# A change to a kernel

A Trainium2 kernel in Tile. Each change is traced through the code before it is run; then its result is given, and at the end why.

## The inputs

From the reference program:

~~~python
D_MODEL = 2048
BATCH = 1
SEQ = 256
DEPTH = 2
MIX_WIDTH = D_MODEL
DN_HEADS = 8
DN_HEAD_DIM = (MIX_WIDTH // 2) // DN_HEADS
DN_WIDTH = DN_HEADS * DN_HEAD_DIM
CONV_K = 4
CHUNK = 64
AT_HEAD_DIM = 64
AT_Q_HEADS = (MIX_WIDTH - DN_WIDTH) // AT_HEAD_DIM
AT_KV_HEADS = 2
AT_WIDTH = AT_Q_HEADS * AT_HEAD_DIM
AT_KV_WIDTH = AT_KV_HEADS * AT_HEAD_DIM
WINDOW = 128
ROPE_THETA = 10000.0
COL_SIZES = (3 * DN_WIDTH, DN_WIDTH, DN_HEADS, DN_HEADS, AT_WIDTH, AT_KV_WIDTH, AT_KV_WIDTH)
IN_COLS = 3 * DN_WIDTH + DN_WIDTH + 2 * DN_HEADS + AT_WIDTH + 2 * AT_KV_WIDTH
FFN_DIM = ((8 * D_MODEL + 3 * 256 - 1) // (3 * 256)) * 256
N_MOD = 6
EPS = 1e-6
kernel_name = "hybrid_deltanet_swa_sink_adaln_block"
_drawn_inputs = setup_inputs
def setup_inputs(seed: int = 0) -> dict:
    key = jax.random.key(seed)
    ks = jax.random.split(key, 20)
    f32 = jnp.float32
    nrm = lambda k, shp, s: jax.random.normal(k, shp, f32) * s
    return {
        "x": nrm(ks[0], (BATCH, SEQ, D_MODEL), 1.0),
        "c": nrm(ks[1], (BATCH, D_MODEL), 1.0),
        "ln_mix": 1.0 + nrm(ks[2], (DEPTH, D_MODEL), 0.02),
        "ln_ffn": 1.0 + nrm(ks[3], (DEPTH, D_MODEL), 0.02),
        "w_ada": nrm(ks[4], (DEPTH, D_MODEL, N_MOD * D_MODEL), D_MODEL ** -0.5),
        "b_ada": nrm(ks[5], (DEPTH, N_MOD * D_MODEL), 0.02),
        "w_in": nrm(ks[6], (DEPTH, D_MODEL, IN_COLS), D_MODEL ** -0.5),
        "dn_conv_w": nrm(ks[7], (DEPTH, CONV_K, 3 * DN_WIDTH), CONV_K ** -0.5),
        "dn_a_log": jnp.log(jax.random.uniform(ks[8], (DEPTH, DN_HEADS), f32, 1.0, 16.0)),
        "dn_dt_bias": jnp.log(jnp.expm1(jax.random.uniform(ks[9], (DEPTH, DN_HEADS), f32, 0.001, 0.1))),
        "dn_norm_w": 1.0 + nrm(ks[10], (DEPTH, DN_HEAD_DIM), 0.02),
        "attn_sinks": nrm(ks[11], (DEPTH, AT_Q_HEADS), 0.5),
        "w_out": nrm(ks[12], (DEPTH, MIX_WIDTH, D_MODEL), MIX_WIDTH ** -0.5),
        "w_gate_up": nrm(ks[13], (DEPTH, D_MODEL, 2 * FFN_DIM), D_MODEL ** -0.5),
        "w_down": nrm(ks[14], (DEPTH, FFN_DIM, D_MODEL), FFN_DIM ** -0.5),
        "ln_final": 1.0 + nrm(ks[15], (D_MODEL,), 0.02),
    }
def setup_inputs(seed=0):
    import zlib
    import numpy as np
    out = dict(_drawn_inputs(seed))
    spreads = {}
    factors = {'ln_mix': 3.748,
     'ln_ffn': 3.098,
     'dn_norm_w': 6.136,
     'attn_sinks': 42.515,
     'ln_final': 7.824}
    for name, (base, spread) in spreads.items():
        noise = np.random.default_rng([zlib.crc32(name.encode()), seed]).standard_normal(out[name].shape)
        drawn = base * np.exp(spread * noise) if base else spread * noise
        out[name] = __import__('jax').numpy.asarray(drawn.astype(out[name].dtype))
    for name, factor in factors.items():
        out[name] = (out[name] * factor).astype(out[name].dtype)
    return out
~~~

## The kernel

This version passes the check below. Parts that the changes do not touch are left out, as marked.

~~~python
import numpy as np
import concourse.bass as bass
import concourse.tile as tile
from concourse import mybir
F32 = mybir.dt.float32
F32R = mybir.dt.float32r
AF = mybir.ActivationFunctionType
ALU = mybir.AluOpType
PSUM = bass.MemoryType.PSUM
D, T, L, H, NH, FT = 2048, 256, 2, 8, 16, 44
KT = D // 128
NF, NB = 11, 4
EPS = 1e-6
LEVELS = (1, 2, 4, 8, 16, 32, 64)
NEG = -1e30
class Cols:
    def __init__(self):
        self.n, self.at = 0, {}
    def add(self, name, n):
        self.at[name] = (self.n, n)
        self.n += n
CONST = Cols()
for _n, _w in (("ident", 128), ("triX", 256), ("ls", 128), ("amask", 256), ("ev", 1), ("cos", 256), ("sin", 256)):
    CONST.add(_n, _w)
for _b in LEVELS:
    CONST.add(f"m{_b}", 128 // _b)
PAR = Cols()
PAR.add("ln_final", 16)
for _l in range(L):
    for _n, _w in (("ln_mix", 16), ("ln_ffn", 16), ("conv", 96), ("norm_w", 1), ("sink", 16), ("a_log", 8), ("dt", 8)):
        PAR.add(f"{_n}{_l}", _w)
def constants():
    p = np.arange(128)[:, None]
    j = np.arange(128)[None, :]
    out = {"ident": p == j, "triX": np.concatenate([j >= p, np.ones((128, 128))], 1), "ls": p > j}
    own = np.where(j <= p, 0.0, NEG)
    out["amask"] = np.concatenate([np.where(j > p, 0.0, NEG), own], 1)
    out["ev"] = -1.0 * (p % 2 == 0)
    inv = 10000.0 ** (-np.arange(32, dtype=np.float32) * np.float32(2.0) / np.float32(64))
    ang = np.arange(T, dtype=np.float32)[None, :] * inv.astype(np.float32)[np.arange(128) % 32][:, None]
    out["cos"] = np.cos(ang.astype(np.float64))
    out["sin"] = np.sin(ang.astype(np.float64)) * np.where(p % 64 < 32, -1.0, 1.0)
    for b in LEVELS:
        n = np.arange(128 // b)[None, :] % (64 // b)
        out[f"m{b}"] = -1.0 * ((p // (2 * b) == n) & ((p // b) % 2 == 1))
    return np.concatenate([np.asarray(out[k], np.float32) for k in CONST.at], 1)
class Build:
    def __init__(self, tc, sb, ps):
        self.tc, self.nc, self.sb, self.ps = tc, tc.nc, sb, ps
        self.k = 0
    def t(self, tag, shape, dt=F32, bufs=None):
        self.k += 1
        return self.sb.tile(shape, dt, tag=tag, name=f"{tag}_{self.k}", bufs=bufs)
    def big(self):
        self.k += 1
        return self.ps.tile([128, 512], F32, tag="pm", name=f"pm_{self.k}", bufs=3)
    def small(self):
        self.k += 1
        return self.ps.tile([128, 512], F32, tag="psm", name=f"psm_{self.k}", bufs=5)
P_, V_ = "P", "V"
class Steps:
    def __init__(self):
        self.live = []
    def add(self, gen, phase=V_, wait=1):
        item = [gen, phase, wait]
        self.live.append(item)
        return item
    def run(self, phase):
        for item in list(self.live):
# ... lines 70 to 76 left out
            except StopIteration:
                self.live.remove(item)
                continue
            item[1], item[2] = r if isinstance(r, tuple) else (r, 0)
    def tick(self, between=None):
        self.run(P_)
        if between:
            between()
        self.run(V_)
    def drain(self):
        while self.live:
            self.tick()
class Weights:
    AHEAD, SPLIT = 6, 2
    def __init__(self, b):
        self.b, self.units, self.got = b, [], {}
        self.loaded = self.used = 0
    def add(self, src, n):
        self.units.append((src, n))
    def load(self, upto):
        b = self.b
        while self.loaded < min(upto, len(self.units)):
            src, n = self.units[self.loaded]
            w = b.t("w", [128, 1024], bufs=4)
            b.nc.sync.dma_start(out=w[:, : n * 128], in_=src)
            self.got[self.loaded] = [w, []]
            self.loaded += 1
    def split(self, u, part):
        if u >= len(self.units):
            return
        self.load(u + 1)
        b, n = self.b, self.units[u][1]
        w, parts = self.got[u]
        if len(parts) > part:
            return
        lo, hi = 4 * part, min(n, 4 * part + 4)
        if hi <= lo:
            return
        wh = b.t("wh", [128, 4, 128], F32R, bufs=8)
        wl = b.t("wl", [128, 4, 128], F32R, bufs=8)
        wv = w[:, lo * 128 : hi * 128].rearrange("p (k c) -> p k c", c=128)
        b.nc.scalar.copy(out=wh[:, : hi - lo, :], in_=wv)
        b.nc.vector.tensor_tensor(
            out=wl[:, : hi - lo, :], in0=wv, in1=wh[:, : hi - lo, :].bitcast(F32), op=ALU.subtract
        )
        parts.append((wh, wl))
    def pair(self, u, k):
        wh, wl = self.got[u][1][k // 4]
        return wh[:, k % 4, :], wl[:, k % 4, :]
def trunk(tc, xT, bada, crow, par, con, w_in, w_ba, w_ada, w_out, w_gu, w_dn, out):
    nc = tc.nc
    with (
        tc.tile_pool(name="sb", bufs=1) as sb,
        tc.tile_pool(name="ps", bufs=1, space=PSUM) as ps,
        tc.manual_schedule(),
    ):
        b = Build(tc, sb, ps)
        S = Steps()
        pr = b.t("par", [128, PAR.n])
        cn = b.t("con", [128, CONST.n])
        x = b.t("x", [128, KT, T])
        cs = b.t("cs", [128, D])
        mod = b.t("mod", [128, L, 96])
        nc.sync.dma_start(out=cs, in_=crow)
        nc.sync.dma_start(out=mod, in_=bada)
        nc.sync.dma_start(out=pr, in_=par)
        nc.sync.dma_start(out=x[:, 0:8, :], in_=xT[:, 0:8, :])
        nc.sync.dma_start(out=x[:, 8:16, :], in_=xT[:, 8:16, :])
        nc.sync.dma_start(out=cn, in_=con)
        def P(name, lo=0, hi=None):
            a, n = PAR.at[name]
            return pr[:, a + lo : a + (n if hi is None else hi)]
        def C(name):
            a, n = CONST.at[name]
            return cn[:, a : a + n]
        ident, triX, ls = C("ident"), C("triX"), C("ls")
        tri, ones = triX[:, 0:128], triX[:, 128:256]
        one = ones[:, 0:1]
        half_c = b.t("halfc", [128, 2, 2])
        nc.vector.memset(half_c[:, 0, :], 0.5)
        nc.vector.memset(half_c[:, 1, :], -0.5)
        W = Weights(b)
        for l in range(L):
            for i in range(42):
                for u in range(2):
                    W.add(w_in[l, i][:, u * 1024 : u * 1024 + 1024], 8)
            for half in range(2):
                for c in range(KT):
                    W.add(w_out[l, half, c // 2][:, (c % 2) * 1024 : (c % 2) * 1024 + 1024], 8)
            for nb in range(NB):
                for f in range(NF):
                    for g in range(2):
                        for u in range(2):
                            W.add(w_gu[l, nb * NF + f, g][:, u * 1024 : u * 1024 + 1024], 8)
                for k in range(KT):
                    W.add(w_dn[l, nb, k][:, 0:768], 6)
                    W.add(w_dn[l, nb, k][:, 768:1408], 5)
        per_layer = len(W.units) // L
        for i in range(4):
            cv = cs[:, i * 512 : i * 512 + 512]
            th = b.t("kq", [128, 512], bufs=2)
            nc.scalar.activation(out=th, in_=cv, func=AF.Tanh, scale=0.5)
            nc.vector.tensor_scalar(out=th, in0=th, scalar1=0.5, scalar2=0.5, op0=ALU.mult, op1=ALU.add)
            nc.vector.tensor_tensor(out=cv, in0=th, in1=cv, op=ALU.mult)
        class Ada:
            def __init__(self):
                self.todo = [
                    (l, m, k, i) for l in range(L) for m in (1, 0, 2, 4, 3, 5) for k in range(KT) for i in range(2)
                ]
                self.pos = {it: n for n, it in enumerate(self.todo)}
                self.nload = self.ndone = 0
                self.tiles = {}
                e = lambda l, u: l * per_layer + u - 8
                self.due = [(64, 0), (160, e(0, 116)), (192, e(0, 160)), (352, e(1, 0)), (384, e(1, 160))]
            def want(self, u):
                lo_n, lo_u = self.due[0]
                for n, uu in self.due[1:]:
                    if u < uu:
                        return lo_n + int((n - lo_n) * (u - lo_u) / (uu - lo_u) + 0.999)
                    lo_n, lo_u = n, uu
                return lo_n
            def load(self, tag="wada", unit=0):
                l, m, k, i = self.todo[self.nload]
                w = b.t(tag, [128, 1024], bufs=4 if tag == "w" else 3)
                nc.sync.dma_start(out=w, in_=w_ada[l, m, k][:, i * 1024 : i * 1024 + 1024])
                self.tiles[self.nload] = (w, unit)
                self.nload += 1
            def compute(self, eng):
                l, m, k, i = self.todo[self.ndone]
                w, _ = self.tiles.pop(self.ndone)
                self.ndone += 1
                if i == 0:
                    self.part = b.t("n2", [128, 2], bufs=4)
                part = self.part
                ci, pi = cs[:, i * 1024 : i * 1024 + 1024], part[:, i : i + 1]
                if eng == "dve":
                    nc.vector.tensor_tensor_reduce(
                        out=w, in0=w, in1=ci, scale=1.0, scalar=0.0, op0=ALU.mult, op1=ALU.add, accum_out=pi
                    )
                else:
                    nc.gpsimd.tensor_tensor(out=w, in0=w, in1=ci, op=ALU.mult)
                    yield V_, 3
                    nc.scalar.activation(out=w, in_=w, func=AF.Copy, accum_out=pi)
                    yield V_, 1
                if i == 1:
                    at = m * 16 + k
                    nc.vector.scalar_tensor_tensor(
                        out=mod[:, l, at : at + 1], in0=part[:, 0:1], scalar=part[:, 1:2],
                        in1=mod[:, l, at : at + 1], op0=ALU.add, op1=ALU.add,
                    )
            def through(self, l, m):
                last = self.pos[l, m, KT - 1, 1]
                while self.ndone <= last:
                    if self.nload == self.ndone:
                        self.load()
                    for _ in self.compute("dve"):
                        pass
            def unit(self, u, t, ffn):
                if t == 0:
                    n = min(self.want(u + 3), len(self.todo))
                    while self.nload < n and self.nload - self.ndone < 3:
                        self.load(unit=u)
                elif t == 2 and self.nload > self.ndone and self.tiles[self.ndone][1] <= u - 2:
                    S.add(self.compute("dve" if ffn and (self.ndone // 2) % 2 else "pool"), wait=0)
        ada = Ada()
        phase = {"ffn": False}
        def M(l, m, lo=0, hi=16):
            return mod[:, l, m * 16 + lo : m * 16 + hi]
        def mm3(q, wp, a, first, last):
            wh, wl = wp
            nc.tensor.matmul(q, wh, a[:, 0, :], start=first, stop=False)
            nc.tensor.matmul(q, wh, a[:, 1, :], start=False, stop=False)
            nc.tensor.matmul(q, wl, a[:, 0, :], start=False, stop=last)
        def gemm(acts):
            q = b.big()[:, 0:T]
            n, done = len(acts), 0
            while done < n:
                u = W.used
                m = W.units[u][1]
                W.split(u, 0)
                W.split(u, 1)
                for t in range((m + 1) // 2):
                    ada.unit(u, t, phase["ffn"])
                    if t == 2:
                        W.load(u + W.AHEAD + 1)
                    S.tick((lambda: W.split(u + W.SPLIT, t // 2)) if t in (0, 2) else None)
                    for k in range(2 * t, min(m, 2 * t + 2)):
                        while acts[done + k] is None:
                            S.tick()
                        mm3(q, W.pair(u, k), acts[done + k], done + k == 0, done + k == n - 1)
                W.got.pop(u)
                W.used += 1
                done += m
            return q
        def gemm_pair(make):
            qs = [b.big()[:, 0:T] for _ in range(2)]
            u = W.used
            for k, a in enumerate(make()):
                for i in range(2):
                    mm3(qs[i], W.pair(u + 2 * i + k // 8, k % 8), a, k == 0, k == KT - 1)
                if k % 4 == 3:
                    W.split(u + 4 + k // 8, k // 4 % 2)
                    W.load(u + 4 + k // 4)
            for v in range(4):
                W.got.pop(u + v)
            W.used += 4
            W.load(W.used + W.AHEAD)
            return qs
        def act_tile():
            return b.t("act", [128, 2, T], F32R, bufs=31)
        def split_act(src, outs, at):
            a = act_tile()
            nc.scalar.copy(out=a[:, 0, :], in_=src)
            yield V_
            nc.vector.tensor_tensor(out=a[:, 1, :], in0=src, in1=a[:, 0, :].bitcast(F32), op=ALU.subtract)
            outs[at] = a
        def power(out, in_, which):
            nc.gpsimd.tensor_tensor(out=out, in0=in_, in1=half_c[:, which, :], op=ALU.pow)
        sums = {}
        def square_in(key, k):
            sq = b.t("th", [128, T], bufs=2)
            nc.scalar.activation(out=sq, in_=x[:, k, :], func=AF.Square)
            yield V_
            if k == 0:
                sums[key] = b.t("sacc", [128, T], bufs=1)
                nc.vector.tensor_copy(out=sums[key], in_=sq)
            else:
                nc.vector.tensor_tensor(out=sums[key], in0=sums[key], in1=sq, op=ALU.add)
        def rms(key):
            s = sums[key]
            q = b.small()
            for tb in range(2):
                nc.tensor.matmul(q[:, tb : tb + 1], s[:, tb * 128 : (tb + 1) * 128], one, start=True, stop=True)
            m = b.t("n2", [128, 2], bufs=4)
            nc.vector.tensor_scalar(out=m, in0=q[:, 0:2], scalar1=1.0 / D, scalar2=EPS, op0=ALU.mult, op1=ALU.add)
            r = b.t("n2r", [128, 2], bufs=2)
            power(r, m, 1)
            dg = b.t("do", [128, 2, 128], bufs=2)
            for tb in range(2):
                nc.vector.tensor_scalar(out=dg[:, tb, :], in0=ident, scalar1=r[:, tb : tb + 1], scalar2=None, op0=ALU.mult)
            q2 = b.small()
            nc.tensor.matmul(q2[:, 0:T], ones, dg.rearrange("p a c -> p (a c)"), start=True, stop=True)
            rb = b.t("ry", [128, T], bufs=2)
            nc.scalar.copy(out=rb, in_=q2[:, 0:T])
            return rb
        def normed(key, ln, l, sh, sc):
            S.drain()
            g = b.t("gain", [128, 16], bufs=2)
            nc.vector.scalar_tensor_tensor(out=g, in0=M(l, sc), scalar=1.0, in1=ln, op0=ALU.add, op1=ALU.mult)
            rb = rms(key)
            for v in range(4):
                for part in range(2):
                    W.split(W.used + v, part)
            hs = []
            def make():
                for k in range(KT):
                    y = b.t("th", [128, T], bufs=2)
                    nc.vector.scalar_tensor_tensor(
                        out=y, in0=x[:, k, :], scalar=g[:, k : k + 1], in1=rb, op0=ALU.mult, op1=ALU.mult
                    )
                    a = act_tile()
                    s1 = M(l, sh, k, k + 1)
                    nc.scalar.activation(out=a[:, 0, :], in_=y, func=AF.Identity, bias=s1)
                    nc.vector.scalar_tensor_tensor(
                        out=a[:, 1, :], in0=y, scalar=s1, in1=a[:, 0, :].bitcast(F32), op0=ALU.add, op1=ALU.subtract
                    )
                    hs.append(a)
                    yield a
            return hs, make
        def add_x(q, gt, k, key=None):
            nc.vector.scalar_tensor_tensor(
                out=x[:, k, :], in0=q, scalar=gt[:, k : k + 1], in1=x[:, k, :], op0=ALU.mult, op1=ALU.add
            )
            if key:
                yield V_
                yield from square_in(key, k)
        def betas(l, hs, got):
            w = b.t("cv", [128, 16, 16], bufs=4)
            nc.sync.dma_start(out=w, in_=w_ba[l])
            yield V_, 5
            ws = b.t("kq", [128, 16, 2, 16], F32R, bufs=2)
            nc.scalar.copy(out=ws[:, :, 0, :], in_=w)
            yield V_
            nc.vector.tensor_tensor(out=ws[:, :, 1, :], in0=w, in1=ws[:, :, 0, :].bitcast(F32), op=ALU.subtract)
            ba = b.t("ba", [128, 2, 16], bufs=1)
            for tb in range(2):
                yield P_
                q = b.small()
                for k in range(KT):
                    at = slice(tb * 128, (tb + 1) * 128)
                    nc.tensor.matmul(
                        q[:, 0:32], hs[k][:, 0, at], ws[:, k, :, :].rearrange("p a c -> p (a c)"), start=k == 0, stop=False
                    )
                    nc.tensor.matmul(q[:, 0:16], hs[k][:, 1, at], ws[:, k, 0, :], start=False, stop=k == KT - 1)
                yield V_
                lo = b.t("balo", [128, 16], bufs=1)
                nc.scalar.copy(out=lo, in_=q[:, 16:32])
                yield V_
                nc.vector.tensor_tensor(out=ba[:, tb, :], in0=q[:, 0:16], in1=lo, op=ALU.add)
            yield V_
            beta = b.t("beta", [128, 2, 8], bufs=2)
            nc.scalar.activation(out=beta, in_=ba[:, :, 0:8], func=AF.Tanh, scale=0.5)
            na = b.t("nega", [128, 8], bufs=1)
            nc.scalar.activation(out=na, in_=P(f"a_log{l}"), func=AF.Exp)
            v, u, s, s2, y = (b.t(n, [128, 2, 8], bufs=1) for n in ("sp_v", "sp_u", "sp_s", "sp_s2", "sp_y"))
            for tb in range(2):
                nc.vector.tensor_tensor(out=v[:, tb, :], in0=ba[:, tb, 8:16], in1=P(f"dt{l}"), op=ALU.add)
            nc.vector.scalar_tensor_tensor(out=u, in0=v, scalar=-1.0, in1=v, op0=ALU.mult, op1=ALU.max)
            yield V_
            nc.scalar.activation(out=u, in_=u, func=AF.Exp, scale=-1.0)
            nc.vector.tensor_scalar(out=beta, in0=beta, scalar1=0.5, scalar2=0.5, op0=ALU.mult, op1=ALU.add)
            nc.vector.tensor_scalar(out=na, in0=na, scalar1=-1.0, scalar2=None, op0=ALU.mult)
            yield V_
            nc.vector.tensor_scalar(out=s, in0=u, scalar1=2.0, scalar2=None, op0=ALU.add)
            nc.vector.reciprocal(out=s, in_=s)
            nc.vector.tensor_tensor(out=s, in0=s, in1=u, op=ALU.mult)
            nc.vector.tensor_tensor(out=s2, in0=s, in1=s, op=ALU.mult)
            nc.vector.tensor_scalar(out=y, in0=s2, scalar1=2.0 / 15, scalar2=2.0 / 13, op0=ALU.mult, op1=ALU.add)
            for n in (11, 9, 7, 5, 3, 1):
                nc.vector.tensor_tensor(out=y, in0=y, in1=s2, op=ALU.mult)
                nc.vector.tensor_scalar(out=y, in0=y, scalar1=2.0 / n, scalar2=None, op0=ALU.add)
                if n in (9, 5):
                    yield V_
            nc.vector.tensor_tensor(out=y, in0=y, in1=s, op=ALU.mult)
            g = b.t("g", [128, 2, 8], bufs=2)
            nc.vector.scalar_tensor_tensor(out=g, in0=v, scalar=0.0, in1=y, op0=ALU.max, op1=ALU.add)
            for tb in range(2):
                nc.vector.tensor_tensor(out=g[:, tb, :], in0=g[:, tb, :], in1=na, op=ALU.mult)
            got += [beta, g]
        def rope(q, res):
            xs = b.t("cv", [128, T], bufs=4)
            y = b.t("ry", [128, T], bufs=2)
            for i in range(4):
                nc.scalar.copy(out=xs[i * 32 : i * 32 + 32, :], in_=q[(i ^ 1) * 32 : (i ^ 1) * 32 + 32, :])
                if i == 1:
                    yield V_
            yield V_, 1
            nc.vector.tensor_tensor(out=y, in0=q, in1=C("cos"), op=ALU.mult)
            nc.gpsimd.tensor_tensor(out=xs, in0=xs, in1=C("sin"), op=ALU.mult)
            yield V_, 1
            nc.vector.tensor_tensor(out=y, in0=y, in1=xs, op=ALU.add)
            res.append(y)
        def kv_heads(l, qk, qv, got):
            vT = b.t("cv", [128, T], bufs=4)
            nc.scalar.copy(out=vT, in_=qv)
            res = []
            yield from rope(qk, res)
            k = res[0]
            yield P_
            v = b.t("av", [128, 2, 128], bufs=1)
            q = b.small()
            for tb in range(2):
                nc.tensor.transpose(q[:, tb * 128 : tb * 128 + 128], vT[:, tb * 128 : tb * 128 + 128], ident)
            yield V_
            kks = []
            for n in range(2):
                kk = b.t("ak", [128, T], bufs=2)
                for hh in range(2):
                    nc.scalar.copy(out=kk[hh * 64 : hh * 64 + 64, :], in_=k[n * 64 : n * 64 + 64, :])
                kks.append(kk)
            nc.vector.tensor_copy(out=v.rearrange("p a c -> p (a c)"), in_=q[:, 0:256])
            ns = b.t("nsink", [128, 16], bufs=2)
            nc.vector.tensor_scalar(out=ns, in0=P(f"sink{l}"), scalar1=-1.0, scalar2=None, op0=ALU.mult)
            got += kks + [v, ns]
        SPANS = ((0, 0, 128), (1, 128, 384))
        def attention(l, j, q, kv, outs):
            res = []
            yield from rope(q, res)
            while len(kv) < 4 or (j and outs[j - 1] is None):
                yield P_
            yield P_, 1
            q = res[0]
            kk, v, ns = kv[j // 4], kv[2], kv[3]
            vh = v[:, :, (j // 4) * 64 : (j // 4) * 64 + 64]
            rd = b.t("ard", [128, 2, 2], bufs=2)
            ss, sms = [b.small() for _ in range(2)], []
            for lo, hi, k0, k1 in ((0, 128, 0, 128), (128, 384, 0, 256)):
                for hh in range(2):
# ... lines 455 to 457 left out
            for hh in range(2):
# ... lines 459 to 462 left out
                for tb, lo, hi in SPANS:
                    ma = C("amask")[:, 128:256] if tb == 0 else C("amask")
                    nc.vector.tensor_tensor_reduce(
                        out=sm[:, lo:hi], in0=s[:, lo:hi], in1=ma, scale=1.0, scalar=-3e38,
# ... lines 467 to 522 left out
        def twice_silu(out, y):
            th = b.t("th", [128, T], bufs=2)
            nc.scalar.activation(out=th, in_=y, func=AF.Tanh, scale=0.5)
            yield V_
            nc.vector.scalar_tensor_tensor(out=out, in0=th, scalar=1.0, in1=y, op0=ALU.add, op1=ALU.mult)
        def conv_silu(l, out, q, ct, st, name):
            cw = P(f"conv{l}", ct * 4, ct * 4 + 4)
            y = b.t("cv", [128, T], bufs=4)
            nc.scalar.activation(out=y, in_=q, func=AF.Copy, scale=cw[:, 3:4])
            yield V_
            for d in (1, 2, 3):
                nc.vector.scalar_tensor_tensor(
                    out=y[:, d:], in0=q[:, : T - d], scalar=cw[:, 3 - d : 4 - d], in1=y[:, d:], op0=ALU.mult, op1=ALU.add
                )
                if d == 2:
                    yield V_
            yield V_
            yield from twice_silu(out, y)
            st[name] = out
        def gate(q, st):
            z = b.t("z", [128, T], bufs=2)
            yield from twice_silu(z, q)
            st["z"] = z
        def pairs(ap, s):
            return ap.rearrange("p (m two b) -> p m two b", two=2, b=s)
        ytl = {}
# ... lines 549 to 551 left out
        def delta(l, h, st, outs):
# ... lines 553 to 564 left out
            E = b.t("w3", [128, 384], bufs=5)
# ... lines 566 to 595 left out
            B = b.t("B", [128, 2, 384], bufs=2)
# ... lines 597 to 605 left out
            MT = B[:, 0, :]
            U = b.t("U", [128, 256], bufs=2)
# ... lines 608 to 611 left out
            for s in LEVELS:
                yield P_, 1
                Y = ytl[s]
# ... lines 615 to 676 left out
                if s == 8:
                    V = b.t("V", [128, 2, 128], bufs=2)
                    for tb in range(2):
                        nc.scalar.activation(
                            out=V[:, tb, :], in_=qv[:, tb * 128 : tb * 128 + 128], func=AF.Copy,
                            scale=rk[:, tb : tb + 1],
                        )
                    sq = b.t("cv", [128, T], bufs=4)
                    nc.scalar.activation(out=sq, in_=kq[:, 1, :], func=AF.Square)
                if s == 16:
                    qn = b.t("qn", [128, 2], bufs=2)
# ... lines 688 to 691 left out
            yield P_, 1
            q1 = b.small()
            nc.tensor.matmul(q1[:, 0:128], U[:, 0:128], V[:, 0, :], start=True, stop=True)
            yield V_
            nc.scalar.copy(out=y[:, 0, :], in_=q1[:, 0:128])
            yield P_, 1
            q1 = b.small()
            nc.tensor.matmul(q1[:, 0:128], MT[:, 128:256], y[:, 0, :], start=True, stop=True)
            yield V_
            nc.vector.tensor_tensor(out=V[:, 1, :], in0=V[:, 1, :], in1=q1[:, 0:128], op=ALU.subtract)
            yield P_, 1
            q2 = b.small()
            nc.tensor.matmul(q2[:, 0:128], U[:, 128:256], V[:, 1, :], start=True, stop=True)
            yield V_
            nc.scalar.copy(out=y[:, 1, :], in_=q2[:, 0:128])
            yield P_, 1
            I = B[:, 1, :]
            qo = b.small()
            nc.tensor.matmul(qo[:, 0:128], I[:, 0:128], y[:, 0, :], start=True, stop=True)
            nc.tensor.matmul(qo[:, 128:256], I[:, 128:256], y[:, 0, :], start=True, stop=False)
# ... lines 712 to 714 left out
            for tb in range(2):
                junk = b.t("junk", [128, 128], bufs=2)
                nc.scalar.activation(
                    out=junk, in_=qo[:, tb * 128 : tb * 128 + 128], func=AF.Square, accum_out=so[:, tb : tb + 1]
                )
            yield V_
# ... lines 721 to 725 left out
            for tb in range(2):
                nc.scalar.activation(
                    out=o[:, tb, :], in_=qo[:, tb * 128 : tb * 128 + 128], func=AF.Copy, scale=f[:, tb : tb + 1]
                )
            yield P_, 1
            while "z" not in st or (h == H - 1 and "end" not in st):
                yield P_
            qt = b.small()
            for tb in range(2):
                nc.tensor.transpose(qt[:, tb * 128 : tb * 128 + 128], o[:, tb, :], ident)
            yield V_
            y2 = b.t("dn", [128, T], bufs=2)
            nc.vector.scalar_tensor_tensor(
                out=y2, in0=qt[:, 0:T], scalar=nw[l], in1=st["z"], op0=ALU.mult, op1=ALU.mult
            )
            yield V_
            yield from split_act(y2, outs, h)
        def swiglu(qg, qu, mids, f):
            sg = b.t("th", [128, T], bufs=2)
            nc.scalar.activation(out=sg, in_=qg, func=AF.Silu)
            yield V_
            md = b.t("dn", [128, T], bufs=2)
            nc.vector.tensor_tensor(out=md, in0=qu, in1=sg, op=ALU.mult)
            yield V_
            yield from split_act(md, mids, f)
        nw = []
        for l in range(L):
            t_ = b.t(f"nw{l}", [128, 1])
            nc.vector.tensor_scalar(out=t_, in0=P(f"norm_w{l}"), scalar1=0.5, scalar2=None, op0=ALU.mult)
            nw.append(t_)
        for n in range(6):
            ada.load("wada" if n % 2 else "w")
        for k in range(KT):
            for _ in square_in("m0", k):
                pass
        for n in range(64):
            for _ in ada.compute("dve"):
                pass
            if ada.nload < 64:
                ada.load("wada" if ada.nload % 2 else "w")
        W.load(4)
        for l in range(L):
            phase["ffn"] = False
            ada.through(l, 0)
            hs, make = normed(f"m{l}", P(f"ln_mix{l}"), l, 0, 1)
            qk, qv = gemm_pair(make)
            kv, bgs = [], []
            S.add(kv_heads(l, qk, qv, kv))
            S.add(betas(l, hs, bgs))
            at_out, dn_out = [None] * 8, [None] * 8
            for h in range(H):
                S.add(attention(l, h, gemm(hs), kv, at_out))
                while h > 1 and dn_out[h - 2] is None:
                    S.tick()
                kq = b.t("kq", [128, 2, T], bufs=2)
                st = {"kq": kq, "bg": bgs}
                S.add(conv_silu(l, kq[:, 0, :], gemm(hs), 8 + h, st, "k"))
                S.add(delta(l, h, st, dn_out))
                S.add(conv_silu(l, kq[:, 1, :], gemm(hs), h, st, "q"))
                vT = b.t("cv", [128, T], bufs=4)
                S.add(conv_silu(l, vT, gemm(hs), 16 + h, st, "v"))
                S.add(gate(gemm(hs), st))
            st["end"] = True
            ada.through(l, 2)
            for k in range(KT):
                S.add(add_x(gemm(at_out), M(l, 2), k))
            for k in range(KT):
                S.add(add_x(gemm(dn_out), M(l, 2), k, f"f{l}"))
            ada.through(l, 3)
            hs, make = normed(f"f{l}", P(f"ln_ffn{l}"), l, 3, 4)
            phase["ffn"] = True
            for nb in range(NB):
                mids = [None] * NF
                for f in range(NF):
                    qs = gemm_pair(make) if nb == f == 0 else [gemm(hs) for _ in range(2)]
                    S.add(swiglu(*qs, mids, f))
                if nb == 0:
                    ada.through(l, 5)
                for k in range(KT):
                    S.add(add_x(gemm(mids), M(l, 5), k, f"m{l + 1}" if nb == NB - 1 else None))
        S.drain()
        rb = rms(f"m{L}")
        for k in range(KT):
            y = b.t("th", [128, T], bufs=2)
            nc.vector.scalar_tensor_tensor(
                out=y, in0=x[:, k, :], scalar=P("ln_final", k, k + 1), in1=rb, op0=ALU.mult, op1=ALU.mult
            )
            nc.sync.dma_start(out=out[k], in_=y)
def kernel(**inputs):
    import concourse.bacc as bacc
    from concourse.bass_utils import run_bass_kernel_spmd
    a = {k: np.asarray(v) for k, v in inputs.items()}
    cc = np.ascontiguousarray
    def col(v):
        return v.reshape(-1, 128).T
    def row(v):
        return np.broadcast_to(v[None, :], (128, v.size))
    pars = {"ln_final": col(a["ln_final"])}
    for l in range(L):
        pars[f"ln_mix{l}"] = col(a["ln_mix"][l])
        pars[f"ln_ffn{l}"] = col(a["ln_ffn"][l])
        pars[f"conv{l}"] = a["dn_conv_w"][l].reshape(4, 24, 128).transpose(2, 1, 0).reshape(128, 96)
        pars[f"norm_w{l}"] = a["dn_norm_w"][l][:, None]
        pars[f"sink{l}"] = row(a["attn_sinks"][l])
        pars[f"a_log{l}"] = row(a["dn_a_log"][l])
        pars[f"dt{l}"] = row(a["dn_dt_bias"][l])
    order = [5136, 5264]
    for h in range(H):
        order += [4112 + 128 * h, 1024 + 128 * h, 128 * h, 2048 + 128 * h, 3072 + 128 * h]
    w_in = a["w_in"].reshape(L, KT, 128, -1)
    ins = {
        "xT": cc(a["x"][0].T.reshape(KT, 128, T).transpose(1, 0, 2)),
        "bada": cc(a["b_ada"].reshape(L, 96, 128).transpose(2, 0, 1)),
        "crow": cc(row(a["c"][0])),
        "par": cc(np.concatenate([pars[k] for k in PAR.at], 1)),
        "con": constants(),
        "w_in": cc(np.stack([w_in[..., c : c + 128] for c in order], 1).transpose(0, 1, 3, 2, 4)).reshape(L, 42, 128, 2048),
        "w_ba": cc(w_in[..., 4096:4112].transpose(0, 2, 1, 3)),
        "w_ada": cc(a["w_ada"].reshape(L, D, 6, KT, 128).transpose(0, 2, 3, 4, 1)),
        "w_out": cc(
            a["w_out"].reshape(L, 2, 8, 128, 8, 2, 128)[:, ::-1].transpose(0, 1, 4, 3, 5, 2, 6)
        ).reshape(L, 2, 8, 128, 2048),
        "w_gu": cc(a["w_gate_up"].reshape(L, KT, 128, 2, FT, 128).transpose(0, 4, 3, 2, 1, 5)).reshape(L, FT, 2, 128, 2048),
        "w_dn": cc(a["w_down"].reshape(L, NB, NF, 128, KT, 128).transpose(0, 1, 4, 3, 2, 5)).reshape(
            L, NB, KT, 128, NF * 128
        ),
    }
    nc = bacc.Bacc("TRN2", target_bir_lowering=False, num_devices=1)
    args = [nc.dram_tensor(n, v.shape, mybir.dt.from_np(v.dtype), kind="ExternalInput").ap() for n, v in ins.items()]
    args.append(nc.dram_tensor("out", (KT, 128, T), F32, kind="ExternalOutput").ap())
    with tile.TileContext(nc) as tc:
        trunk(tc, *args)
    r = run_bass_kernel_spmd(nc, [ins], core_ids=[0])
    y = np.asarray(r.results[0]["out"]).reshape(D, T)
    return cc(y.T)[None]
~~~

## The check

Each version is built for the chip and then run in the instruction-level simulator with its race detector on. The run must end, and the outputs must be finite and agree with the reference within bounds. A version can fail by a data race, a semaphore race, a deadlock, NaN or inf, wrong values, a read of memory that it has not written, or a refusal by the build. The simulator fills memory that was never written with NaN and refuses most reads of bytes that still belong to an earlier tile. Tile gives a tile its slot at its first write; tiles of one tag take their slots in the order in which the code first writes them, while other ready work may be reordered; a deadlock over slots is found when the kernel is built.

## Change 1, to the kernel above

~~~diff
--- before.py
+++ after.py
@@ -93,6 +93,14 @@
         self.loaded = self.used = 0
     def add(self, src, n):
         self.units.append((src, n))
+    def tile(self, src):
+        for u in range(2):
+            self.add(src[:, u * 1024 : u * 1024 + 1024], 8)
+    def quad(self, srcs):
+        srcs = list(srcs)
+        for u in range(2):
+            for src in srcs:
+                self.add(src[:, u * 1024 : u * 1024 + 1024], 8)
     def load(self, upto):
         b = self.b
         while self.loaded < min(upto, len(self.units)):
@@ -157,17 +165,17 @@
         nc.vector.memset(half_c[:, 1, :], -0.5)
         W = Weights(b)
         for l in range(L):
-            for i in range(42):
-                for u in range(2):
-                    W.add(w_in[l, i][:, u * 1024 : u * 1024 + 1024], 8)
+            W.quad(w_in[l, i] for i in range(4))
+            for i in range(4, 42):
+                W.tile(w_in[l, i])
             for half in range(2):
                 for c in range(KT):
                     W.add(w_out[l, half, c // 2][:, (c % 2) * 1024 : (c % 2) * 1024 + 1024], 8)
+            W.quad(w_gu[l, f, g] for f in range(2) for g in range(2))
             for nb in range(NB):
-                for f in range(NF):
+                for f in range(2 if nb == 0 else 0, NF):
                     for g in range(2):
-                        for u in range(2):
-                            W.add(w_gu[l, nb * NF + f, g][:, u * 1024 : u * 1024 + 1024], 8)
+                        W.tile(w_gu[l, nb * NF + f, g])
                 for k in range(KT):
                     W.add(w_dn[l, nb, k][:, 0:768], 6)
                     W.add(w_dn[l, nb, k][:, 768:1408], 5)
@@ -187,7 +195,9 @@
                 self.nload = self.ndone = 0
                 self.tiles = {}
                 e = lambda l, u: l * per_layer + u - 8
-                self.due = [(64, 0), (160, e(0, 116)), (192, e(0, 160)), (352, e(1, 0)), (384, e(1, 160))]
+                self.due = [
+                    (64, 0), (160, e(0, 116)), (192, e(0, 160)), (304, e(1, 0)), (352, e(1, 116)), (384, e(1, 160))
+                ]
             def want(self, u):
                 lo_n, lo_u = self.due[0]
                 for n, uu in self.due[1:]:
@@ -268,20 +278,26 @@
                 W.used += 1
                 done += m
             return q
-        def gemm_pair(make):
-            qs = [b.big()[:, 0:T] for _ in range(2)]
+        def gemm_quad(make):
+            qs = [b.big() if i < 2 else b.small() for i in range(4)]
             u = W.used
             for k, a in enumerate(make()):
-                for i in range(2):
-                    mm3(qs[i], W.pair(u + 2 * i + k // 8, k % 8), a, k == 0, k == KT - 1)
-                if k % 4 == 3:
-                    W.split(u + 4 + k // 8, k // 4 % 2)
-                    W.load(u + 4 + k // 4)
-            for v in range(4):
-                W.got.pop(u + v)
-            W.used += 4
+                for i in range(4):
+                    v = u + 4 * (k // 8) + i
+                    W.split(v, k % 8 // 4)
+                    mm3(qs[i][:, 0:T], W.pair(v, k % 8), a, k == 0, k == KT - 1)
+                    if k % 4 == 3 and k < KT - 1:
+                        W.split(v + 4 * (k // 4 % 2), (k // 4 + 1) % 2)
+                if k == 4:
+                    W.load(u + 8)
+                if k % 8 == 7:
+                    for i in range(4):
+                        W.got.pop(u + 4 * (k // 8) + i)
+                if k > 8 and k % 2:
+                    W.load(u + 8 + (k - 7) // 2)
+            W.used += 8
             W.load(W.used + W.AHEAD)
-            return qs
+            return [q[:, 0:T] for q in qs]
         def act_tile():
             return b.t("act", [128, 2, T], F32R, bufs=31)
         def split_act(src, outs, at):
@@ -312,8 +328,10 @@
             r = b.t("n2r", [128, 2], bufs=2)
             power(r, m, 1)
             dg = b.t("do", [128, 2, 128], bufs=2)
-            for tb in range(2):
-                nc.vector.tensor_scalar(out=dg[:, tb, :], in0=ident, scalar1=r[:, tb : tb + 1], scalar2=None, op0=ALU.mult)
+            nc.vector.tensor_tensor(
+                out=dg, in0=ident.unsqueeze(1).to_broadcast([128, 2, 128]),
+                in1=r.unsqueeze(2).to_broadcast([128, 2, 128]), op=ALU.mult,
+            )
             q2 = b.small()
             nc.tensor.matmul(q2[:, 0:T], ones, dg.rearrange("p a c -> p (a c)"), start=True, stop=True)
             rb = b.t("ry", [128, T], bufs=2)
@@ -323,22 +341,27 @@
             S.drain()
             g = b.t("gain", [128, 16], bufs=2)
             nc.vector.scalar_tensor_tensor(out=g, in0=M(l, sc), scalar=1.0, in1=ln, op0=ALU.add, op1=ALU.mult)
+            for v in (2, 3):
+                W.split(W.used + v, 0)
             rb = rms(key)
-            for v in range(4):
-                for part in range(2):
-                    W.split(W.used + v, part)
             hs = []
             def make():
-                for k in range(KT):
-                    y = b.t("th", [128, T], bufs=2)
+                ys = []
+                def scaled(k):
+                    y = b.t("cv", [128, T], bufs=4)
                     nc.vector.scalar_tensor_tensor(
                         out=y, in0=x[:, k, :], scalar=g[:, k : k + 1], in1=rb, op0=ALU.mult, op1=ALU.mult
                     )
+                    ys.append(y)
+                scaled(0)
+                for k in range(KT):
+                    if k < KT - 1:
+                        scaled(k + 1)
                     a = act_tile()
                     s1 = M(l, sh, k, k + 1)
-                    nc.scalar.activation(out=a[:, 0, :], in_=y, func=AF.Identity, bias=s1)
+                    nc.scalar.activation(out=a[:, 0, :], in_=ys[k], func=AF.Identity, bias=s1)
                     nc.vector.scalar_tensor_tensor(
-                        out=a[:, 1, :], in0=y, scalar=s1, in1=a[:, 0, :].bitcast(F32), op0=ALU.add, op1=ALU.subtract
+                        out=a[:, 1, :], in0=ys[k], scalar=s1, in1=a[:, 0, :].bitcast(F32), op0=ALU.add, op1=ALU.subtract
                     )
                     hs.append(a)
                     yield a
@@ -350,14 +373,10 @@
             if key:
                 yield V_
                 yield from square_in(key, k)
-        def betas(l, hs, got):
-            w = b.t("cv", [128, 16, 16], bufs=4)
-            nc.sync.dma_start(out=w, in_=w_ba[l])
-            yield V_, 5
-            ws = b.t("kq", [128, 16, 2, 16], F32R, bufs=2)
-            nc.scalar.copy(out=ws[:, :, 0, :], in_=w)
-            yield V_
-            nc.vector.tensor_tensor(out=ws[:, :, 1, :], in0=w, in1=ws[:, :, 0, :].bitcast(F32), op=ALU.subtract)
+            if key == f"m{L}":
+                yield V_
+                nc.scalar.activation(out=x[:, k, :], in_=x[:, k, :], func=AF.Copy, scale=P("ln_final", k, k + 1))
+        def betas(l, hs, ws, got):
             ba = b.t("ba", [128, 2, 16], bufs=1)
             for tb in range(2):
                 yield P_
@@ -768,18 +787,23 @@
             phase["ffn"] = False
             ada.through(l, 0)
             hs, make = normed(f"m{l}", P(f"ln_mix{l}"), l, 0, 1)
-            qk, qv = gemm_pair(make)
+            wba = b.t("cv", [128, 16, 16], bufs=4)
+            nc.sync.dma_start(out=wba, in_=w_ba[l])
+            qk, qv, qq, qk0 = gemm_quad(make)
             kv, bgs = [], []
+            ws = b.t("kq", [128, 16, 2, 16], F32R, bufs=2)
+            nc.scalar.copy(out=ws[:, :, 0, :], in_=wba)
+            nc.vector.tensor_tensor(out=ws[:, :, 1, :], in0=wba, in1=ws[:, :, 0, :].bitcast(F32), op=ALU.subtract)
             S.add(kv_heads(l, qk, qv, kv))
-            S.add(betas(l, hs, bgs))
+            S.add(betas(l, hs, ws, bgs))
             at_out, dn_out = [None] * 8, [None] * 8
             for h in range(H):
-                S.add(attention(l, h, gemm(hs), kv, at_out))
+                S.add(attention(l, h, gemm(hs) if h else qq, kv, at_out))
                 while h > 1 and dn_out[h - 2] is None:
                     S.tick()
                 kq = b.t("kq", [128, 2, T], bufs=2)
                 st = {"kq": kq, "bg": bgs}
-                S.add(conv_silu(l, kq[:, 0, :], gemm(hs), 8 + h, st, "k"))
+                S.add(conv_silu(l, kq[:, 0, :], gemm(hs) if h else qk0, 8 + h, st, "k"))
                 S.add(delta(l, h, st, dn_out))
                 S.add(conv_silu(l, kq[:, 1, :], gemm(hs), h, st, "q"))
                 vT = b.t("cv", [128, T], bufs=4)
@@ -796,21 +820,22 @@
             phase["ffn"] = True
             for nb in range(NB):
                 mids = [None] * NF
-                for f in range(NF):
-                    qs = gemm_pair(make) if nb == f == 0 else [gemm(hs) for _ in range(2)]
-                    S.add(swiglu(*qs, mids, f))
+                if nb == 0:
+                    qs = gemm_quad(make)
+                    for f in range(2):
+                        S.add(swiglu(*qs[2 * f : 2 * f + 2], mids, f))
+                for f in range(0 if nb else 2, NF):
+                    S.add(swiglu(gemm(hs), gemm(hs), mids, f))
                 if nb == 0:
                     ada.through(l, 5)
                 for k in range(KT):
                     S.add(add_x(gemm(mids), M(l, 5), k, f"m{l + 1}" if nb == NB - 1 else None))
         S.drain()
-        rb = rms(f"m{L}")
-        for k in range(KT):
-            y = b.t("th", [128, T], bufs=2)
-            nc.vector.scalar_tensor_tensor(
-                out=y, in0=x[:, k, :], scalar=P("ln_final", k, k + 1), in1=rb, op0=ALU.mult, op1=ALU.mult
-            )
-            nc.sync.dma_start(out=out[k], in_=y)
+        rb = rms(f"m{L}").unsqueeze(1).to_broadcast([128, 2, T])
+        for i, k in enumerate(range(0, KT, 2)):
+            eng = nc.gpsimd if i in (2, 5) else nc.vector
+            eng.tensor_tensor(out=x[:, k : k + 2, :], in0=x[:, k : k + 2, :], in1=rb, op=ALU.mult)
+            nc.sync.dma_start(out=out[:, k : k + 2, :], in_=x[:, k : k + 2, :])
 def kernel(**inputs):
     import concourse.bacc as bacc
     from concourse.bass_utils import run_bass_kernel_spmd
@@ -852,9 +877,9 @@
     }
     nc = bacc.Bacc("TRN2", target_bir_lowering=False, num_devices=1)
     args = [nc.dram_tensor(n, v.shape, mybir.dt.from_np(v.dtype), kind="ExternalInput").ap() for n, v in ins.items()]
-    args.append(nc.dram_tensor("out", (KT, 128, T), F32, kind="ExternalOutput").ap())
+    args.append(nc.dram_tensor("out", (128, KT, T), F32, kind="ExternalOutput").ap())
     with tile.TileContext(nc) as tc:
         trunk(tc, *args)
     r = run_bass_kernel_spmd(nc, [ins], core_ids=[0])
-    y = np.asarray(r.results[0]["out"]).reshape(D, T)
+    y = np.asarray(r.results[0]["out"]).transpose(1, 0, 2).reshape(D, T)
     return cc(y.T)[None]
~~~

### Trace

**Step 1. Hunks.**
- `Weights.tile`, `Weights.quad`: unit order. For four tiles, first halves come first, then second halves.
- Unit list: `w_in` 0..3 and `w_gu` f 0..1 become quads; the rest follows as tiles.
- `ada.due`: a new point list, with 304 at e(1,0) and 352 at e(1,116).
- `gemm_quad`: two `pm` and two `psm` banks, 8 units, new `split`/`load` points on tags `w`, `wh`, `wl`.
- `rms`: one broadcast `tensor_tensor` fills `dg`.
- `normed`: early splits of units 2 and 3 part 0; `y` moves from `th` to `cv`, one ahead.
- `add_x`: in-place `ln_final` scale for key `m2`.
- `betas`: takes `ws`; the load goes to `wba` (`cv`) before the quad, `ws` (`kq`) after it.
- Layer loops: `qq` and `qk0` serve head 0; FFN f 0..1 come from the quad.
- Final: `x` times `rb`, Pool for i = 2 and 5, `out` becomes (128, KT, T), host transpose.

**Step 2. Does unit order match use?** Mix quad units u+0..3 are columns 0..1023 of `w_in` 0..3, and u+4..7 are their second halves. The loop takes `v = u + 4 * (k // 8) + i`: k=0 gives u+i, k=7 u+i, k=8 and k=15 u+4+i, with `k % 8` inside. That is right. `order` gives 5136 (k), 5264 (v), 4112 (head 0 query), 1024 (head 0 delta k), which matches `qk, qv, qq, qk0`. Next come 0, 2048, 3072, which match q, v, gate. In the FFN, (f0,g0), (f0,g1), (f1,g0), (f1,g1) match `qs[2*f : 2*f+2]`; `range(2 if nb == 0 else 0, NF)` matches the consumer loop. Python evaluates `gemm(hs), gemm(hs)` left to right, gate first. Unit count is still 84+32+304 = 420.

**Step 3. Are parts split before use and in order?** Entry after a gemm: units u and u+1 are fully split, and `normed` adds (u+2,0), (u+3,0): 6 of 8 `wh`. At layer 0, only (2,0), (3,0) exist, and k=0 adds (0,0), (1,0). k=3 calls `W.split(v + 0, 1)`, giving 8 tiles. k=7 calls `W.split(v + 4, 0)`: four new tiles take the slots of the first parts, last read by matmuls of k=3. k=11 calls `W.split(v, 1)` on u+4+i, taking slots freed by k=7. Part 0 always precedes part 1, so `parts` indices hold. `pop` at k=7 removes u..u+3, and k=8 addresses u+4 onward.

**Step 4. Can the `w` slots (4) lock?** Entry after a gemm: loaded to u+6 exclusive; u+2..u+5 hold four slots. k=3 finishes u+2 and u+3, and k=4 loads u+6, u+7. k=9 issues the load of u+8 while u+4..u+7 hold slots; k=11 splits those, and nothing between needs the sync queue. k=15 reaches u+12 exclusive, then `W.load(W.used + W.AHEAD)` adds two DMAs that wait for slots. The next gemm splits its unit at once, then u'+2, then u'+1; that frees three. A `wada` load behind them is computed two units later at the earliest, after those splits. Layer 0 starts with four units, all split by k=3. No cycle.

**Step 5. Does `wba` held in `cv` block the `y` ring?** `wba` takes one of four slots and is read only after the quad; 16 `y` tiles share three. `scaled(k+1)` precedes reads of `ys[k]`, so two are live. A strict ring would make y3 wait for `wba`. Is it one? In the passing kernel FFN `hs` (16 `act` tiles) lives through all `nb` while 44 `mids` pass through 31 slots. That is impossible in a strict ring, and slots come from a free pool. Closed.

**Step 6. `cv`, `ry`, `kq` after the quad.** The first ticks can hold the `vT` of `kv_heads`, its `xs`, the attention `xs`, and the conv `y`: four. `wba`'s two reads are already issued. The next conv `y` comes after a gemm of 8 ticks, when the rope and conv tiles are done. `ry` holds the two rope results; `rb` was last read at k=15. `kq` holds `ws` then `kq` of head 0; head 1 writes its own only after three more gemms, and the `ws` matmuls run early. Parts of `delta` are left out; nothing there is assumed.

**Step 7. PSUM.** `rms` uses two `psm` banks, both read before the quad outputs need more than five. `qq` is last read at rope's `mult`, `qk0` at d=3, a few ticks in; beside them `betas` holds one. `pm` has qk, qv and the next gemm's bank; `kv_heads` frees them inside that gemm, and `swiglu` likewise. Each quad group has its own bank, so `start` clears no other group.

**Step 8. `ada` timing: can `through` meet a pending Pool compute with half a pair missing?** Quads skip 8 units. Layer 0 mix: loads start at u=8, the first compute at u=10, then one per unit: item 159 at u=105, before `through(0, 3)` at 116; item 95 at u=41, before 84. FFN: from about u=126, item 191 near u=157, and it ends before 160. Layer 1: `due` gives 304 by e(1,0), where item 255 is needed; 352 by u=528, where 351 is needed at 536; 383 is computed near u=571, needed at 580. No forced remainder overlaps an unfinished pair.

**Step 9. `rms` broadcast.** `ident.unsqueeze(1)` repeats over the middle dim and `r.unsqueeze(2)` over the last: dg[p,tb,c] = ident[p,c]·r[p,tb], the same values. Both inputs are in SBUF at partition 0, so the Vector engine page's warning in the Trainium skill on two SBUF inputs in different quadrants does not apply.

**Step 10. `betas`.** `ws[:,:,0]` and `ws[:,:,1]` are written in full before `S.add`; the PE reads wait on both. `ba`, `lo` and `got` are unchanged.

**Step 11. `add_x` tail.** For `m2` the Square reads x before the in-place Copy, both on ScalarE, and `sums` keeps unscaled squares. Only the last `nb` of l=1 has this key; `m1` and `f0` do not. Each k is scaled once, and `S.drain()` completes all before the product. The scale is a [128,1] column of `pr`, as with conv weights.

**Step 12. Output.** `rb` as [128,2,256] multiplies x[:, k:k+2]; k=0,2,..,14 covers 16. Pool reads and writes SBUF only, which the Trainium skill's GPSIMD page permits. Each DMA follows its producer through the tracked tile. Host `transpose(1, 0, 2)` restores (KT,128,T), so rows are k·128+p.

**Step 13. Space.** No new tag and no larger tile on `cv` (1 KiB either way) or `kq`; the SBUF sum does not grow.

**Step 14. Weighing.** No fault was reached. The riskiest new access is the `wba` slot held across the quad's `y` tiles, closed by `b.t("cv", ..., bufs=4)` with two live `y` and the free-pool evidence of step 5. The remaining doubt is slot pressure near the omitted `delta` and attention lines. The forecast is a pass.

Verdict before the run: it passes the check (chance of passing: 84 in 100).

### Result

The version passed the check.

## Why change 1 passed

A near version deadlocked:

~~~text
DeadlockException: Deadlock detected!
Tile w_222_799 (needed by I-800, InstDMACopy from kernel.py::109) is waiting for a slot of tag 'w' of pool 'sb' (bufs=4); all of that tag's slots are held by w_211_725, w_216_761, w_220_795, w_221_797.
Tile cv_240_839 (needed by I-840, InstActivation from kernel.py::554) is waiting for a slot of tag 'cv' of pool 'sb' (bufs=4); all of that tag's slots are held by cv_148_447, cv_234_827, cv_235_829, cv_238_835.
If the tiles on a line above must be live at the same time, raise bufs= for their tag or give some of them another tag.
  line 882, in kernel: with tile.TileContext(nc) as tc:
~~~

From that version to this one:

~~~diff
--- before.py
+++ after.py
@@ -377,9 +377,5 @@
                 yield V_
                 nc.scalar.activation(out=x[:, k, :], in_=x[:, k, :], func=AF.Copy, scale=P("ln_final", k, k + 1))
-        def betas(l, hs, w, got):
-            ws = b.t("kq", [128, 16, 2, 16], F32R, bufs=2)
-            nc.scalar.copy(out=ws[:, :, 0, :], in_=w)
-            yield V_
-            nc.vector.tensor_tensor(out=ws[:, :, 1, :], in0=w, in1=ws[:, :, 0, :].bitcast(F32), op=ALU.subtract)
+        def betas(l, hs, ws, got):
             ba = b.t("ba", [128, 2, 16], bufs=1)
             for tb in range(2):
@@ -796,6 +792,9 @@
             qk, qv, qq, qk0 = gemm_quad(make)
             kv, bgs = [], []
+            ws = b.t("kq", [128, 16, 2, 16], F32R, bufs=2)
+            nc.scalar.copy(out=ws[:, :, 0, :], in_=wba)
+            nc.vector.tensor_tensor(out=ws[:, :, 1, :], in0=wba, in1=ws[:, :, 0, :].bitcast(F32), op=ALU.subtract)
             S.add(kv_heads(l, qk, qv, kv))
-            S.add(betas(l, hs, wba, bgs))
+            S.add(betas(l, hs, ws, bgs))
             at_out, dn_out = [None] * 8, [None] * 8
             for h in range(H):
~~~

The tightest place is tag `cv` (`bufs=4`) in the tick that first runs the steps added after `gemm_quad`. It is likely the second tick, since `S.add` gives each step `wait=1`. Head 0 now takes `qq` and `qk0` from the quad, so no gemm separates its steps from `kv_heads` and `betas`. That tick first writes `vT` and `xs` of `kv_heads`, then attention's `xs`, then `y` of `conv_silu`: four tiles, exactly the ring. `wba` must therefore be free already. The main body ensures it by issuing both reads, `nc.scalar.copy(out=ws[:, :, 0, :], in_=wba)` and the subtract, before `S.add(kv_heads(...))`.

In the near version the subtract stood in `betas` behind a `yield V_`, so it came a step later than conv's first activation. The message lists `cv_148_447`, the early tile, as still held beside `cv_234_827`, `cv_235_829` and `cv_238_835`. The name counter fits the order `vT`, `xs`, rope `y`, `ws`, `xs`, rope `y`, conv `y`, which ends at `cv_240_839`, the waiting activation. The tile roles are likely, since the message does not name them. The `w_222_799` wait is likely a consequence: the splits that would free `w` slots come later.

The deciding rule comes from the message and the code: a first write waits for a slot of its tag, and if the last reader of the needed slot is issued after that write and is held up behind it, the slot is never freed.

On a chip. No chip run of this version is shown, and a pass in the simulator leaves that open.

The trace in hindsight. The forecast was right. Step 6 decided it: it counts four `cv` tiles in the first ticks and notes that "`wba`'s two reads are already issued". Step 14 names the quad's `y` tiles as riskiest instead.

Step 6, "only after three more gemms", is false: five gemms lie between (q, v, gate, then head 1's attention and k). Step 8, "item 159 at u=105", is false: `want(106)` is 159, so it loads at u=104 and is computed at 106. Step 8, "item 191 near u=157", is false: the mix phase already loads up to 168 items, giving about u=150. The margins stand.

Steps 6 and 8 lean on `run`, partly left out. The pass settles the doubt about slots near the omitted lines, for the simulator.

To carry over. When a load and its conversion move around a block that also removes gemms between queued generators, list every tile of the shared tag first written in the tick where those generators first run, and check that the early tile's last reader is issued before the write that needs the last slot.
